# A change to a kernel

A Trainium2 kernel in raw Bass. Each change is traced through the code before it is run; then its result is given, and at the end why.

## The inputs

From the reference program:

~~~python
D_MODEL = 1024
BATCH = 1
SEQ = 256
DEPTH = 2
GRID_W = 64
CTX_LEN = 256
HEAD_DIM = 64
ROPE_THETA = 10000.0
Q_BLOCK = 128
MLA_HEADS = 8
MLA_Q_RANK = 256
MLA_KV_RANK = 128
MLA_NOPE = 64
MLA_ROPE = 32
MLA_V = 64
SWA_HEADS = 8
SWA_KV_HEADS = 2
SWA_GROUP = SWA_HEADS // SWA_KV_HEADS
WINDOW = 128
DIFF_HEADS = D_MODEL // (2 * HEAD_DIM)
D_FF = 2816
ALPHA = (2 * DEPTH) ** 0.25
BETA = (8 * DEPTH) ** -0.25
LN_EPS = 1e-5
RMS_EPS = 1e-6
NEG_INF = -1e30
N_EVEN = (DEPTH + 1) // 2
N_ODD = DEPTH // 2
EVEN_Q_SIZES = (MLA_Q_RANK, SWA_HEADS * HEAD_DIM)
EVEN_KV_SIZES = (MLA_KV_RANK, MLA_ROPE, SWA_KV_HEADS * HEAD_DIM, SWA_KV_HEADS * HEAD_DIM)
EVEN_Q_COLS = sum(EVEN_Q_SIZES)
EVEN_IN = EVEN_Q_COLS + sum(EVEN_KV_SIZES)
EVEN_OUT = MLA_HEADS * MLA_V + SWA_HEADS * HEAD_DIM
DIFF_QK_COLS = DIFF_HEADS * 2 * HEAD_DIM
ODD_IN = 3 * DIFF_QK_COLS
ODD_OUT = DIFF_HEADS * 2 * HEAD_DIM
DEPTH_2 = 1
D_MIX = 2 * D_MODEL
D_SSD = D_MIX // 2
D_SC = D_MIX - D_SSD
CHUNK = 128
def setup_inputs(seed=0):
    out = dict(first_inputs(seed))
    for name, value in second_inputs(seed + 1).items():
        if name != "x":
            out[name + "_2"] = value
    return out
def setup_inputs(seed=0):
    import zlib
    import numpy as np
    out = dict(_drawn_inputs(seed))
    spreads = {}
    factors = {'b_mod': 4.126,
     'ffn_conv_b': 6.977,
     'mla_q_norm': 8.0,
     'mla_w_qb': 3.184,
     'mla_kv_norm': 8.0,
     'swa_sink': 8.0,
     'diff_lam_q1': 3.116,
     'diff_lam_k2': 5.614,
     'diff_subln_g': 35.689,
     'sc_norm_2': 3.288,
     'norm_ffn_2': 2.896,
     'router_group_b_2': 33.216,
     'router_expert_b_2': 3.875,
     'norm_final_2': 22.785}
    for name, (base, spread) in spreads.items():
        noise = np.random.default_rng([zlib.crc32(name.encode()), seed]).standard_normal(out[name].shape)
        drawn = base * np.exp(spread * noise) if base else spread * noise
        out[name] = __import__('jax').numpy.asarray(drawn.astype(out[name].dtype))
    for name, factor in factors.items():
        out[name] = (out[name] * factor).astype(out[name].dtype)
    return out
~~~

## The kernel

This version passes the check below. Parts that the changes do not touch are left out, as marked.

~~~python
import math
from contextlib import ExitStack, nullcontext
import numpy as np
import concourse.bass as bass
from concourse import mybir
F32 = mybir.dt.float32
F32R = mybir.dt.float32r
ALU = mybir.AluOpType
ACT = mybir.ActivationFunctionType
AX = mybir.AxisListType
D = 1024
F = 2816
NF = F // 128
S = 256
NT = 272
# ... lines 16 to 24 left out
ARENA = 16800
# ... lines 26 to 29 left out
    at, n = {}, 0
# ... lines 31 to 39 left out
        at[name] = (n, cols)
# ... lines 41 to 43 left out
    at, n = {}, 0
# ... lines 45 to 50 left out
        at[name] = (n, cols)
        n += cols
    return at, n
def rope_table(dim):
    row = np.repeat(np.arange(S // 64), 64).astype(np.float32)
# ... lines 56 to 72 left out
    at, n = const_layout()
# ... lines 74 to 120 left out
    for half in range(2):
# ... lines 122 to 139 left out
    for half in range(2):
# ... lines 141 to 154 left out
        i, half = divmod(key[2], 2)
# ... lines 156 to 175 left out
        l, half, j = key[1:]
# ... lines 177 to 188 left out
        half, i = key[1:]
# ... lines 190 to 198 left out
    at, n = vec_layout()
# ... lines 200 to 237 left out
    def up(self, name, *key):
        signal = name.split(".")[0]
        assert self.home.setdefault(signal, self.engine) == self.engine, name
        n = self.count[signal] = self.count.get(signal, 0) + 1
        assert self.value.setdefault((name,) + key, n) == n, (name, key)
        return (self.final[signal] if self.final else None), 1
    def at(self, name, *key):
        if not self.final:
            return None, 1
        return self.final[name.split(".")[0]], self.value[(name,) + key]
class Banks:
    def __init__(self):
        self.of = {}
# ... lines 251 to 254 left out
        self.of[key] = self.order.pop(0)
        return self.of[key], self.freed.get(self.of[key])
    def give(self, bank, *mark):
        self.order.append(bank)
        self.freed[bank] = mark
# ... lines 260 to 267 left out
def build(nc, wts, xin, meta, vecs, conds, csts, out):
# ... lines 269 to 272 left out
    with ExitStack() as ctx:
        sb = lambda name, shape: ctx.enter_context(nc.sbuf_tensor(name, shape, F32))
        sem = lambda name: ctx.enter_context(nc.semaphore(name))
        ring = sb("ring", [128, SLOTS * SLOT])
        X = sb("X", [128, 8, 512])
# ... lines 278 to 282 left out
        arena = sb("arena", [128, ARENA])
# ... lines 284 to 291 left out
        small = sb("small", [128, 256])
        MT = sb("MT", [128, 128])
        cond = sb("cond", [128, 114])
        flag = ctx.enter_context(nc.sbuf_tensor("flag", [128, 1], mybir.dt.int32))
        ps = ctx.enter_context(nc.psum_tensor("ps", [128, 8, 512], F32))
# ... lines 297 to 299 left out
        VEC, CST, XIN, META, COND = (s_v, 16), (s_c, 16), (s_x, 16), (s_m, 16), (s_cd, 16)
        marks, banks, over_banks = Marks(), Banks(), Banks()
        up, at = marks.up, marks.at
        def V(name, i=0, n=1):
            return vec[:, vat[name][0] + i:vat[name][0] + i + n]
        def C(name, n=None):
            return cst[:, cat[name][0]:cat[name][0] + (n or cat[name][1])]
        def B(*key):
            return ps[:, banks.of[key], :]
        def bank(e, *key):
            b, freed = banks.take(*key)
            if freed:
                e.wait_ge(*at(*freed))
            return b
        ident = C("ident")
        EPS5, EPS6 = C("eps5"), C("eps6")
        top = [0]
        def area(*shape):
            n = int(np.prod(shape))
            a = arena[:, top[0]:top[0] + n]
            top[0] += n
            assert top[0] <= ARENA, top[0]
            if len(shape) == 1:
                return a
            if len(shape) == 2:
                return a.rearrange("p (a b) -> p a b", a=shape[0])
            return a.rearrange("p (a b c) -> p a b c", a=shape[0], b=shape[1])
# ... lines 327 to 414 left out
        def act_mod(e, l, c):
# ... lines 416 to 418 left out
            if half:
# ... lines 420 to 422 left out
                e.activation(mrow[:, :], B("mod", l, i)[0:4, :], ACT.Copy).then_inc(*up("mrow", l, i))
# ... lines 424 to 443 left out
        def dve_fold(e, tag, l, sc, sh, gname, bname, lg):
            e.wait_ge(*modulation(l, sc // 8))
            e.wait_ge(*modulation(l, sh // 8))
            for s in range(2):
                e.tensor_tensor(fold[:, s, :], V(f"{gname}{lg}", 0, 8), modv[l][:, sc:sc + 8, s], ALU.mult)
                e.tensor_tensor(fold[:, 4 + s, :], V(f"{bname}{lg}", 0, 8), modv[l][:, sc:sc + 8, s],
                                ALU.mult).then_inc(*up("fold.shift", tag, s))
                e.wait_ge(*at("fold.shift", tag, s))
                e.tensor_tensor(fold[:, 2 + s, :], fold[:, 4 + s, :], modv[l][:, sh:sh + 8, s], ALU.add)
            e.tensor_scalar(lnc[:, 0, :], V(f"{gname}{lg}", 0, 8), ALPHA, None, ALU.mult)
# ... lines 454 to 484 stand in the diff
            e.wait_ge(*at("fold", tag))
            for j in range(8):
                hb = N.HB[:, j % 3, :]
                e.wait_ge(*at("scaled", tag, j))
                if j >= 3:
                    e.wait_ge(*at("norm_low", tag, j - 3))
                for s, a, z in halves(n):
                    if not (s and j % 2):
                        t = e.activation(hb[:, a:z], N.T8[:, j, a:z], ACT.Identity, scale=fold[:, s, j:j + 1],
                                         bias=fold[:, 2 + s, j:j + 1])
                t.then_inc(*up("input", tag, j))
                if n == 512 and j % 2:
                    e.wait_ge(*at("scaled.ctx", tag, j))
                e.wait_ge(*at("input", tag, j))
                e.activation(H[0][:, j, :], hb, ACT.Copy).then_inc(*up("norm_high", tag, j))
# ... lines 500 to 517 stand in the diff
            if n == 512:
# ... lines 519 to 525 stand in the diff
                            e.wait_ge(*at("norm_low", tag, j - 3))
                        e.tensor_scalar(N.HB[:, j % 3, 256:512], N.T8[:, j, 256:512], fold[:, 1, j:j + 1],
                                        fold[:, 3, j:j + 1], ALU.mult, ALU.add).then_inc(*up("scaled.ctx", tag, j))
                if j:
                    i = j - 1
                    e.wait_ge(*at("norm_high", tag, i))
# ... lines 532 to 539 stand in the diff
                width = plan[c][1] // nk
                for m in range(mt_per):
                    j = i * mt_per + m
                    b = bank(e, "out", key, j)
                    for k in range(nk):
                        if j == 0:
                            e.wait_ge(*at(*arrive(k)))
                        t = mm3(e, ps[:, b, 0:n], w, slice(width * k + 128 * m, width * k + 128 * m + 128),
# ... lines 548 to 563 stand in the diff
            for i in range(8 // mt_per):
                c = index[key + (i,)]
                dve_low(e, c)
                for m in range(mt_per):
                    j = i * mt_per + m
                    e.wait_ge(*(at("used", c) if m == mt_per - 1 else at("tile", *key, j)))
                    if j == 0:
# ... lines 571 to 581 stand in the diff
        def ffn_parts(n):
            h2 = lambda a: PARTS[:, a * HALF * 512:a * HALF * 512 + HALF * n].rearrange("p (a b) -> p a b", a=HALF)
            return h2(0), h2(1)
        class Ffn:
            def __init__(self, l, n, arrive, tag):
                area(2 * HALF * 512)
                self.l, self.n, self.arrive, self.tag = l, n, arrive, tag
                self.T, self.SG = area(3, n), area(3, n)
        def pe_ffn(e, F_):
            l, n = F_.l, F_.n
# ... lines 592 to 610 left out
        def act_ffn(e, F_, put_off):
            l, n = F_.l, F_.n
            H2 = ffn_parts(n)
            for half in range(2):
                for i in range(HALF):
# ... lines 616 to 622 left out
                    e.activation(F_.T[:, z, :], B("gate", l, f)[:, 0:n], ACT.Identity, scale=V(f"cw{l}", 22 + f),
                                 bias=V(f"cb{l}", f)).then_inc(*up("middle", l, f))
# ... lines 625 to 627 left out
                    e.activation(F_.SG[:, z, :], F_.T[:, z, :], ACT.Silu).then_inc(*up("silu", l, f))
                    e.wait_ge(*at("gated", l, f))
                    if half and i == 0:
                        e.wait_ge(*at("used", index["down", l, 0, 7]))
                    e.activation(H2[0][:, i, :], F_.SG[:, z, :], ACT.Copy).then_inc(*up("part_high", l, f))
                    if put_off:
                        put_off.pop(0)()
                    if l == 0:
                        act_mod(e, 1, f)
# ... lines 637 to 643 stand in the diff
            nh = n // 256
            for half in range(2):
                for i in range(HALF):
                    f = HALF * half + i
# ... lines 648 to 650 left out
                    t3 = F_.T[:, z, :].rearrange("p (s t) -> p s t", s=nh)
                    dve_low(e, c)
                    e.wait_ge(*at("middle", l, f))
                    e.scalar_tensor_tensor(out=t3[:, :, 1:256], in0=g3[:, :, 0:255], scalar=V(f"cw{l}", f),
# ... lines 655 to 660 left out
                    e.tensor_tensor(F_.SG[:, z, :], F_.SG[:, z, :], B("up", l, f)[:, 0:n],
                                    ALU.mult).then_inc(*up("gated", l, f))
                    e.wait_ge(*at("part_high", l, f))
                    e.tensor_tensor(H2[1][:, i, :], F_.SG[:, z, :], H2[0][:, i, :].bitcast(F32),
                                    ALU.subtract).then_inc(*up("part_low", l, f))
# ... lines 666 to 683 left out
        def dve_rope(e, key, dst, rows, cos, sin, TMP):
# ... lines 685 to 695 left out
            e.tensor_tensor(dst[0:rows, 0:256], dst[0:rows, 0:256], tm, ALU.add).then_inc(*up("rope", *key))
# ... lines 697 to 701 left out
        QA, SQ, RS, HT = area(2, 512), area(2, 512), area(512), area(3, 512)
        top[0] = early
# ... lines 704 to 708 left out
        top[0] = 0
        N00 = Norm("n00", 512)
        top[0] = 0
        F0 = Ffn(0, 512, "n00", "n01")
        top[0] = ARENA - 16 * 512
        N01 = Norm("n01", 512)
        top[0] = 0
        Kd, Vd = area(8, 512), area(4, 1024)
        Qd = X[:, :, 256:512]
        TMPD = area(2, 512)
        PD, PAD, PTD = area(2, 2, 512), area(3, 2, 512), area(2, 4, 256)
        P3 = (PD[:, 0, :, :], PD[:, 1, :, :], TMPD)
        SQ1 = area(256)
        OD = parts(8, 256)
        lm, sg = small[:, 96:104], small[:, 104:105]
        top[0] = ARENA - 16 * 256
        N10 = Norm("n10", 256)
        XL = X[:, :, 0:256]
# ... lines 727 to 734 stand in the diff
                pe_mod(e, 0, c)
            pe_mod_end(e)
            c = index["abin", 0]
            w = weights(e, c)
# ... lines 739 to 778 left out
        def act_keep(e, dst, m, name, done, n=512):
            e.wait_ge(*done)
            e.activation(dst, B(*name)[0:m, 0:n], ACT.Copy).then_inc(*up(*name))
# ... lines 782 to 788 left out
        def act_rms(e, name, n, src):
            for m in range(n):
                e.wait_ge(*(at(name, m) if n > 1 else at(name)))
                e.activation(SQ[:, m, :], src(m), ACT.Square).then_inc(*up("squares", name, m))
            e.wait_ge(*at("sums", name))
            e.activation(RS[:, :], B("sums", name), ACT.Sqrt, bias=EPS6, scale=1.0).then_inc(*up("root", name))
            e.wait_ge(*at("unit", name, n - 1))
        def dve_rms(e, name, n, src, gname, dst):
            e.wait_ge(*at("root", name))
            e.reciprocal(RS[:, :], RS[:, :]).then_inc(*up("unit.inverse", name))
            e.wait_ge(*at("unit.inverse", name))
            for m in range(n):
                e.scalar_tensor_tensor(out=dst(m), in0=src(m), scalar=V(gname, m), in1=RS[:, :], op0=ALU.mult,
                                       op1=ALU.mult).then_inc(*up("unit", name, m))
# ... lines 803 to 1055 left out
        def act_scores(e, run, j, job):
# ... lines 1057 to 1061 left out
            for qt in range(2):
# ... lines 1063 to 1068 left out
                e.activation(PA3[z][qt][:, 0:nk], B("scores", run, j, qt)[:, 0:nk], ACT.Exp,
                             bias=nm[:, c0 + qt:c0 + qt + 1], scale=sc,
                             accum_out=sm[:, c0 + qt:c0 + qt + 1]).then_inc(*up("exp", run, j, qt))
            if kind == "swa":
                for qt in range(2):
                    e.activation(es[:, c0 + qt:c0 + qt + 1], V("sink", h), ACT.Exp, bias=nm[:, c0 + qt:c0 + qt + 1],
                                 scale=1.0).then_inc(*up("exp", run, j, 2 + qt))
# ... lines 1076 to 1112 left out
        def pe_values(e, run, j, job):
            kind, h, lat = job
            r, ot, first, second = job_of(job)
# ... lines 1116 to 1126 left out
        def act_values(e, run, j, job):
            r, ot, first, second = job_of(job)
# ... lines 1129 to 1133 left out
        def dve_values(e, run, j, job):
            r, ot, first, second = job_of(job)
# ... lines 1136 to 1257 left out
        def act_diff(e):
# ... lines 1259 to 1269 left out
            e.activation(SQ1[0:8, :], B("head_sums")[0:8, 0:256], ACT.Sqrt, bias=EPS6[0:8, :],
                         scale=1.0).then_inc(*up("root.head"))
# ... lines 1272 to 1294 left out
                e.scalar_tensor_tensor(out=Qd[:, h, :], in0=Qd[:, h, :], scalar=sg, in1=B("spread", h)[:, 0:256],
                                       op0=ALU.mult, op1=ALU.mult).then_inc(*up("od_unit", h))
# ... lines 1297 to 1315 left out
        def act_diff_scores(e, j):
            c0, z = 4 * (j % 3), j % 3
            e.wait_ge(*at("diff_max.shift", j))
            for qt in range(2):
                for a in range(2):
# ... lines 1321 to 1325 left out
                    e.activation(P3[z][:, qt, :] if a else PAD[:, z, qt, :], B("diff_scores", j, i), ACT.Exp,
                                 bias=nm[:, c0 + i:c0 + i + 1], scale=0.125,
                                 accum_out=sm[:, c0 + i:c0 + i + 1]).then_inc(*up("diff_exp", j, i))
        def dve_diff_scale(e, j):
# ... lines 1330 to 1332 left out
            e.reciprocal(rv[:, cols], sm[:, cols]).then_inc(*up("diff_weighed.share", j, 0))
# ... lines 1334 to 1365 left out
        def pe_head_sum(e, h):
            e.wait_ge(*at("diff_exp.square", h))
# ... lines 1368 to 1371 left out
        def act_diff_values(e, h):
# ... lines 1373 to 1375 left out
            e.activation(SQ1, Qd[:, h, :], ACT.Square).then_inc(*up("diff_exp.square", h))
        YP = parts(16, NT)
        top[0] = 0
        ZS, XC, YC, XD = area(8, NT), area(16, NT), area(8, NT), area(3, 1024)
        CBm, EE = area(4, 656), area(3, 656)
        dtr, dab, dtl, dtt, dA, aex = (area(48) for _ in range(6))
        bias6 = area(96)
# ... lines 1383 to 1385 left out
        SG2 = spare[:, 1360:1648].rearrange("p (a b) -> p a b", a=2)
        YS = XC[:, 8:16, :]
        sc_root = spare[:, 1648:1648 + NT]
        sd_root = ZS[:, 7, :]
# ... lines 1390 to 1408 stand in the diff
            for k in range(8):
                e.wait_ge(*at("normed", arrive, k))
                t = e.matmul(ps[0:n, b, 0:NT], V(w, n * k, n), UB8[arrive][:, k, :], start=k == 0, stop=k == 7)
            t.then_inc(*up("tokens", tag))
            banks.give(b, "token.row", tag)
            b = bank(e, "tokens.turned", tag)
            e.wait_ge(*at("token.row", tag))
            for c in range(3):
                o, m = TOFF[c], TLEN[c]
                t = e.transpose(ps[0:m, b, n * c:n * c + n], row[0:n, o:o + m], ident[0:n, 0:n])
            t.then_inc(*up("tokens.turned", tag))
            banks.give(b, "token.sum", tag)
        def dve_token_row(e, tag, n, row):
            e.wait_ge(*at("tokens", tag))
            e.wait_ge(*at("normed", "mix" if tag == "dt" else "ffn", 7))
            e.tensor_copy(row[0:n, :], B("tokens", tag)[0:n, 0:NT]).then_inc(*up("token.row", tag))
# ... lines 1425 to 1435 left out
        def pe_win(e):
            bank(e, "stat", "mix")
            for j in range(8):
                pe_stat(e, "mix", j, ZS)
            for i in range(12):
                c = index["win", i]
                weights(e, c)
                for m in range(2):
                    f = 2 * i + m
                    pe_win_tile(e, c, m, ("win", f))
                    banks.give(banks.of["win", f], *(("gate_z", f) if f < 8 else ("conv_x", f - 8, 2)))
                if i == 1:
                    pe_by_token(e, "dt", "wdt", 16, sc_root, "mix")
        def act_win(e):
# ... lines 1450 to 1456 stand in the diff
            for i in range(12):
                act_high(e, index["win", i])
                for f in (2 * i - 2, 2 * i - 1):
# ... lines 1460 to 1463 left out
        def act_win_tile(e, f):
            if f < 8:
                e.wait_ge(*win_done(f))
                e.activation(ZS[:, f, :], B("win", f)[:, 0:NT], ACT.Silu).then_inc(*up("gate_z", f))
# ... lines 1468 to 1473 left out
            e.activation(CV[:, z, :], B("win", f)[:, 0:NT], ACT.Identity, scale=V("scw", 48 + x),
                         bias=V("scb", x)).then_inc(*up("conv_tap", x))
            e.wait_ge(*at("conv_x", x, 2))
            e.activation(XC[:, x, :], CV[:, z, :], ACT.Silu).then_inc(*up("xc", x))
        def dve_win_tile(e, f):
# ... lines 1479 to 1483 left out
            for i, a in enumerate((2, 1, 0)):
                sft = 3 - a
                if i:
                    e.wait_ge(*at("conv_x", x, i - 1))
# ... lines 1488 to 1497 stand in the diff
                                ALU.subtract).then_inc(*up("u_low", j))
            for i in range(12):
                dve_low(e, index["win", i])
# ... lines 1501 to 1505 left out
        def act_time(e):
# ... lines 1507 to 1509 left out
            e.activation(dab, dab, ACT.Exp, scale=-1.0).then_inc(*up("time", 1))
            e.activation(aex[:, 0:16], V("alog", 0, 16), ACT.Exp)
            e.wait_ge(*at("time", 1))
            e.activation(dtl, dab, ACT.Ln, bias=1.0, scale=1.0).then_inc(*up("time", 2))
# ... lines 1514 to 1529 left out
        def act_sc_tile(e, f):
            x, part = divmod(f, 3)
            if part == 1:
# ... lines 1533 to 1535 left out
                e.activation(CG[:, x % 2, :], B("win", 24 + f)[:, 0:NT], ACT.Copy).then_inc(*up("sc_gate", x))
            elif part == 2:
                e.wait_ge(*at("sc_out", x, 4))
                e.activation(CG[:, x % 2, :], YC[:, x, :], ACT.Square).then_inc(*up("sc_square", x))
# ... lines 1540 to 1569 left out
        def act_sc_root(e, first, last):
# ... lines 1571 to 1573 left out
            e.activation(sc_root[0:16, :], B("sc_sum", first)[0:16, 0:NT], ACT.Sqrt, bias=EPS6[0:16, :],
                         scale=1.0).then_inc(*up("root.sc", first))
# ... lines 1576 to 1665 left out
        def act_head_decay(e, h):
# ... lines 1667 to 1674 left out
            e.activation(EE[:, z, 400:528], b[:, 144:272], ACT.Exp, bias=bc(5, 128),
                         scale=1.0).then_inc(*up("head_exp.far", h))
# ... lines 1677 to 1815 left out
        def act_last_tiles(e):
# ... lines 1817 to 1819 left out
            e.activation(sd_root[0:4, :], B("group_sums")[0:4, 0:NT], ACT.Sqrt, bias=EPS6[0:4, :],
                         scale=1.0).then_inc(*up("root.group"))
# ... lines 1822 to 1826 left out
        def pe_wout(e):
            bank(e, "stat", "ffn")
            for half in (1, 0):
                for i in range(4):
# ... lines 1831 to 1847 left out
                    if half:
                        b = bank(e, "spread.group", i)
                        e.wait_ge(*at("inverse.group"))
                        e.matmul(ps[:, b, 0:NT], ident[0:4, i:i + 1].to_broadcast([4, 128]), sd_root[0:4, :], start=True,
                                 stop=True).then_inc(*up("spread.group", i))
# ... lines 1853 to 1858 left out
        def act_wout(e):
            for half in (1, 0):
                for i in range(4):
                    act_high(e, index["wout", half, i])
                    if half:
                        if i == 0:
                            act_last_tiles(e)
                        for x in (2 * i, 2 * i + 1):
                            e.wait_ge(*at("ys_unit", x))
                            e.activation(YP[0][:, x, :], YS[:, x, :], ACT.Copy).then_inc(*up("ys_high", x))
                    else:
                        for j in (2 * i, 2 * i + 1):
                            e.wait_ge(*at("mixed", 0, j))
                            e.activation(ZS[:, j, :], R[:, j, :], ACT.Square).then_inc(*up("stat_square_act", "ffn", j))
        def dve_wout(e):
            for half in (1, 0):
                for i in range(4):
# ... lines 1876 to 1884 left out
                    if half:
                        e.wait_ge(*at("spread.group", i))
                        for x in (2 * i, 2 * i + 1):
# ... lines 1888 to 1891 left out
                            e.tensor_tensor(YP[1][:, x, :], YS[:, x, :], YP[0][:, x, :].bitcast(F32),
                                            ALU.subtract).then_inc(*up("ys_low", x))
        top[0] = 0
# ... lines 1895 to 1902 left out
        UM = area(8, NT)
        RSTD = area(NT)
        SGE = area(2, 512)
        CNT, CW = area(16), area(16)
        lg, comb, hot, pr = area(3, 20), area(3, 4, 4), area(3, 3, 4), area(3, 4, 4)
        sel, ew, col = area(3, 4), area(3, 4), area(8, 3)
        gm, m1, m2, ex, gs, w1, w2 = (col[:, i, :] for i in range(7))
        gh, h1, h2 = (hot[:, i, :, :] for i in range(3))
        UB8 = {"mix": UB, "ffn": UM}
        over_g = arena[:, 0:4 * NT].rearrange("p (a b) -> p a b", a=4)
        over_c = arena[:, 4 * NT:5 * NT]
        over_s = arena[:, 5 * NT:5 * NT + 12]
        top[0] = 0
# ... lines 1916 to 1921 stand in the diff
            e.tensor_tensor(h, src, over(m), ALU.is_equal).then_inc(*up("route", name, 1))
            e.wait_ge(*at("route", name, 1))
            e.tensor_tensor(h, h, C("rank").unsqueeze(1).to_broadcast([128, 3, 4]), ALU.mult).then_inc(*up("route", name, 2))
            e.wait_ge(*at("route", name, 2))
            e.tensor_reduce(col[:, 7, :], h, AX.X, ALU.max).then_inc(*up("route", name, 3))
# ... lines 1927 to 1929 left out
        def dve_route(e):
            e.memset(lg.rearrange("p a b -> p (a b)"), 0.0).then_inc(*up("route", "zero"))
            e.wait_ge(*at("route", "zero"))
            e.wait_ge(*at("tokens.turned", "ffn"))
            for c in range(3):
                n = TLEN[c]
                t = e.tensor_tensor(lg[0:n, c, :], B("tokens.turned", "ffn")[0:n, 20 * c:20 * c + 20], V("rb", 0, 20)[0:n, :], ALU.add)
            t.then_inc(*up("token.sum", "ffn"))
            e.wait_ge(*at("token.sum", "ffn"))
# ... lines 1939 to 1941 left out
            e.tensor_tensor(ew, gl, over(gm), ALU.subtract).then_inc(*up("route", "group_gap"))
# ... lines 1943 to 1946 left out
            e.tensor_reduce(sel, pr.rearrange("p c g e -> p c e g"), AX.X, ALU.add).then_inc(*up("route", "logits"))
# ... lines 1948 to 1952 left out
            e.tensor_tensor(ex, m2, m1, ALU.subtract).then_inc(*up("route", "gap"))
            e.wait_ge(*at("route_exp.group"))
            e.tensor_reduce(gs, ew, AX.X, ALU.add).then_inc(*up("route", "group_sum"))
# ... lines 1956 to 1959 left out
            e.reciprocal(w1, w1).then_inc(*up("route", "w1"))
# ... lines 1961 to 1964 left out
            e.tensor_tensor(h1, h1, over(w1), ALU.mult).then_inc(*up("route", "scaled"))
            e.wait_ge(*at("route", "scaled"))
# ... lines 1967 to 2077 left out
        def pe_expert_out(e, x):
            z, y = x % 2, x // 4
            bs = [banks.of["ey", y, n] if x % 4 else bank(e, "ey", y, n) for n in range(2)]
            for i in range(2):
# ... lines 2082 to 2085 left out
                for k in range(2 * i, 2 * i + 2):
                    hs = slice(128 * k, 128 * k + 128)
                    first, last = x % 4 == k == 0, x % 4 == k == 3
# ... lines 2089 to 2271 left out
        def dve_over(e):
# ... lines 2273 to 2284 left out
            for x in range(NE):
                e.wait_ge(*at("over_out.spread", x))
                e.tensor_copy(over_c, O("spread", x)[:, 0:NT]).then_inc(*up("over_added.cols", x))
# ... lines 2288 to 2295 left out
                for j in range(8):
                    e.wait_ge(*at("over_out", x, j))
                    e.tensor_tensor(R[:, j, :], R[:, j, :], O("ed", x, j)[:, 0:NT], ALU.add).then_inc(*up("over_added", x, j))
# ... lines 2299 to 2313 left out
        def tensor_program(e):
# ... lines 2315 to 2325 left out
            pe_norm(e, N11)
# ... lines 2327 to 2333 left out
            bank(e, "stat", "fin")
            for j in range(8):
                pe_stat(e, "fin", j, SQF)
        def scalar_program(e):
# ... lines 2338 to 2350 stand in the diff
            for j in range(8):
                e.wait_ge(*at("scaled", "n11", j))
                e.activation(R[:, j, 16:NT], N11.T8[:, j, :], ACT.Identity, bias=V("ln2b1", j),
                             scale=1.0).then_inc(*up("residual", "n11", j))
# ... lines 2355 to 2361 stand in the diff
                act_over(e)
# ... lines 2363 to 2369 stand in the diff
            dve_fold(e, "n00", 0, 32, 24, "ln1g", "ln1b", 0)
            dve_out(e, ("about",), 512, 2, 0, 16, "n00", ("residual", "x"))
            dve_norm(e, N00, X)
            dve_ffn(e, F0, "n00", ("n01", 1, 8, 0, "ln2g", "ln2b", 0))
            dve_norm(e, N01, X)
            dve_diff_inputs(e)
            dve_diff(e)
            dve_fold(e, "n10", 1, 32, 24, "ln1g", "ln1b", 1)
            dve_out(e, ("dout",), 256, 2, 1, 16, "n10", ("residual", "n01"))
            dve_norm(e, N10, XL)
            dve_ffn(e, F1, "n10")
            dve_norm(e, N11, XL, False)
# ... lines 2382 to 2393 stand in the diff
        def sync_program(e):
            for n, (key, c) in enumerate(plan):
                before = [m for m in range(n) if slot_of[m] == slot_of[n]]
                if before:
                    m = before[-1]
                    e.wait_ge(*(at(*whole_free[plan[m][0]]) if whole[m] else at("low", m)))
                elif slot_of[n] >= SLOTS:
# ... lines 2401 to 2403 left out
                if n == 7:
                    e.dma_start(X.rearrange("p a b -> p (a b)"), xin).then_inc(s_x, 16)
# ... lines 2406 to 2410 left out
            for h in range(2):
                e.wait_ge(*at("normed", "fin", 4 * h + 3))
                e.dma_start(out.rearrange("p (j t) -> p j t", j=8)[:, 4 * h:4 * h + 4, :],
                            OUT[:, 4 * h:4 * h + 4, 16:NT]).then_inc(s_out, 16)
# ... lines 2415 to 2420 stand in the diff
            turned_keys.clear()
            act_rows[0] = None
            banks.begin()
# ... lines 2424 to 2430 stand in the diff
        @block.sync
        def _(e):
# ... lines 2433 to 2439 stand in the diff
        @block.vector
        def _(e):
            run("DVE", vector_program, e)
# ... lines 2443 to 2469 left out
~~~

## The check

Each version is built for the chip and then run in the instruction-level simulator with its race detector on. The run must end, and the outputs must be finite and agree with the reference within bounds. A version can fail by a data race, a semaphore race, a deadlock, NaN or inf, wrong values, a read of memory that it has not written, or a refusal by the build. The simulator fills memory that was never written with NaN and refuses most reads of bytes that still belong to an earlier tile.

## Change 1, to the kernel above

~~~diff
--- before.py
+++ after.py
@@ -454,31 +454,69 @@
             e.tensor_scalar(lnc[:, 1, :], V(f"{bname}{lg}", 0, 8), ALPHA, None, ALU.mult).then_inc(*up("fold", tag))
         class Norm:
             def __init__(self, tag, n):
-                self.tag, self.n = tag, n
-                self.SQ, self.T8, self.HB = area(3, n), area(8, n), area(3, n)
-                self.RS, self.SD = area(n), area(n)
-        def pe_mean(e, tag, n, j):
-            e.wait_ge(*at("y", tag, j))
-            t = e.matmul(ps[:, banks.of["mean", tag], 0:n], C("o1024"), X[:, j, 0:n], start=j == 0, stop=j == 7)
+                self.tag, self.n, self.q = tag, n, n // 4
+                self.T8, self.HB, self.DB = area(8, n), area(3, n), area(n)
+                self.SQ = area(3, n)
+                rows = area(4, n // 4)
+                self.SH, self.MU, self.VR, self.RS = (rows[:, i, :] for i in range(4))
+        OWN = 3
+        def pe_sums(e, b, ones, x, q, start, stop):
+            for g in range(4):
+                t = e.matmul(ps[32 * g:32 * g + 32, b, 0:q], C(ones, 32), x[:, q * g:q * g + q], start=start, stop=stop)
+            return t
+        def pe_spread(e, b, x, q):
+            for g in range(4):
+                t = e.matmul(ps[:, b, q * g:q * g + q], ident[:, 32 * g:32 * g + 1].to_broadcast([128, 128]), x,
+                             start=True, stop=True)
+            return t
+        def pe_shift_sums(e, N):
+            b = bank(e, "shift_sums", N.tag)
+            e.wait_ge(*at("y", N.tag, 0))
+            pe_sums(e, b, "o128", X[:, 0, 0:N.n], N.q, True, True).then_inc(*up("moments.shift_sums", N.tag))
+            banks.give(b, "shift_row", N.tag)
+        def pe_shift(e, N):
+            b = bank(e, "shift", N.tag)
+            e.wait_ge(*at("shift_row", N.tag))
+            pe_spread(e, b, N.SH, N.q).then_inc(*up("moments.shift", N.tag))
+            banks.give(b, "center", N.tag, 7)
+            for i in range(2):
+                bank(e, "moment", N.tag, i)
+        def pe_moments(e, N, j):
+            tag, b = N.tag, [banks.of["moment", N.tag, i] for i in range(2)]
+            e.wait_ge(*(at("center", tag, j) if j < 3 else at("y", tag, j)))
+            pe_sums(e, b[0], "o1024", X[:, j, 0:N.n], N.q, j == 0, j == 7).then_inc(*up("moments.first", tag, j))
+            e.wait_ge(*at("square", tag, j))
+            pe_sums(e, b[1], "o1024", N.SQ[:, j % 3, :], N.q, j == 0, j == 7).then_inc(*up("moments", tag, j))
             if j == 7:
-                t.then_inc(*up("mean", tag))
-                banks.give(banks.of["mean", tag], "center", tag, 7)
+                banks.give(b[0], "variance.square", tag)
+                banks.give(b[1], "variance", tag)
         def pe_norm(e, N):
-            b = bank(e, "var", N.tag)
-            for j in range(8):
-                e.wait_ge(*at("square", N.tag, j))
-                e.matmul(ps[:, b, 0:N.n], C("o1024"), N.SQ[:, j % 3, :], start=j == 0,
-                         stop=j == 7).then_inc(*up("var", N.tag, j))
-            banks.give(b, "root.dev", N.tag)
+            b = bank(e, "mean", N.tag)
+            e.wait_ge(*at("variance.mean", N.tag))
+            pe_spread(e, b, N.MU, N.q).then_inc(*up("mean", N.tag))
+            banks.give(b, "scaled.centered", N.tag, OWN - 1)
+            b = bank(e, "mean_again", N.tag)
+            pe_spread(e, b, N.MU, N.q).then_inc(*up("mean.again", N.tag))
+            banks.give(b, "mean_copy", N.tag)
+            b = bank(e, "unit_dev", N.tag)
+            e.wait_ge(*at("variance.inverse", N.tag))
+            pe_spread(e, b, N.RS, N.q).then_inc(*up("mean.unit_dev", N.tag))
+            banks.give(b, "scaled", N.tag, 7)
+        def act_shift(e, N):
+            e.wait_ge(*at("moments.shift_sums", N.tag))
+            e.activation(N.SH, B("shift_sums", N.tag)[:, 0:N.q], ACT.Copy).then_inc(*up("shift_row", N.tag))
+        def act_squares(e, N, j):
+            tag = N.tag
+            e.wait_ge(*(at("center", tag, j) if j < 3 else at("y", tag, j)))
+            if j >= 3:
+                e.wait_ge(*at("moments", tag, j - 3))
+            e.activation(N.SQ[:, j % 3, :], X[:, j, 0:N.n], ACT.Square).then_inc(*up("square", tag, j))
         def act_norm(e, N, y, full=True):
             tag, n = N.tag, N.n
-            for j in range(8):
-                e.wait_ge(*at("center", tag, j))
-                if j >= 3:
-                    e.wait_ge(*at("var", tag, j - 3))
-                e.activation(N.SQ[:, j % 3, :], y[:, j, :], ACT.Square).then_inc(*up("square", tag, j))
-            e.wait_ge(*at("var", tag, 7))
-            e.activation(N.SD, B("var", tag)[:, 0:n], ACT.Sqrt, bias=EPS5, scale=1.0).then_inc(*up("root.dev", tag))
+            e.wait_ge(*at("variance", tag))
+            e.activation(N.VR, N.VR, ACT.Sqrt, bias=EPS5, scale=1.0).then_inc(*up("root.dev", tag))
+            e.wait_ge(*at("mean.again", tag))
+            e.activation(N.DB, B("mean_again", tag)[:, 0:n], ACT.Copy).then_inc(*up("mean_copy", tag))
             if not full:
                 return
             H = parts(8, n)
@@ -500,18 +538,40 @@
         def act_residual(e, N, y, j, nx):
             e.activation(y[:, j, 0:nx], N.T8[:, j, 0:nx], ACT.Identity, scale=lnc[:, 0, j:j + 1],
                          bias=lnc[:, 1, j:j + 1]).then_inc(*up("residual", N.tag, j))
+        def pool_norm(e, N, y):
+            e.wait_ge(*at("mean_copy", N.tag))
+            for j in range(OWN, 8):
+                e.tensor_tensor(y[:, j, :], y[:, j, :], N.DB, ALU.subtract).then_inc(*up("centered", N.tag, j))
+        def dve_shift(e, N, before):
+            e.wait_ge(*at("moments.shift", N.tag))
+            for j in range(8):
+                e.wait_ge(*(at(*before, j) if j > 2 else at("y", N.tag, j)))
+                e.tensor_tensor(X[:, j, 0:N.n], X[:, j, 0:N.n], B("shift", N.tag)[:, 0:N.n],
+                                ALU.subtract).then_inc(*up("center", N.tag, j))
         def dve_norm(e, N, y, full=True):
-            tag, n = N.tag, N.n
+            tag, n, q = N.tag, N.n, N.q
+            e.wait_ge(*at("moments.first", tag, 7))
+            e.tensor_copy(N.MU, B("moment", tag, 0)[:, 0:q]).then_inc(*up("variance.mean", tag))
+            e.wait_ge(*at("variance.mean", tag))
+            e.tensor_tensor(N.RS, N.MU, B("moment", tag, 0)[:, 0:q], ALU.mult).then_inc(*up("variance.square", tag))
+            e.wait_ge(*at("moments", tag, 7))
+            e.wait_ge(*at("variance.square", tag))
+            e.tensor_tensor(N.VR, B("moment", tag, 1)[:, 0:q], N.RS, ALU.subtract).then_inc(*up("variance", tag))
             e.wait_ge(*at("mean", tag))
-            for j in range(8):
+            def own(j):
                 e.tensor_tensor(y[:, j, :], y[:, j, :], B("mean", tag)[:, 0:n],
-                                ALU.subtract).then_inc(*up("center", tag, j))
+                                ALU.subtract).then_inc(*up("scaled.centered", tag, j))
+            own(0)
             e.wait_ge(*at("root.dev", tag))
-            e.reciprocal(N.RS, N.SD).then_inc(*up("scaled.inverse", tag))
-            e.wait_ge(*at("scaled.inverse", tag))
+            e.reciprocal(N.RS, N.VR).then_inc(*up("variance.inverse", tag))
+            for j in range(1, OWN):
+                own(j)
+            e.wait_ge(*at("mean.unit_dev", tag))
+            unit = B("unit_dev", tag)[:, 0:n]
             if not full:
                 for j in range(8):
-                    e.scalar_tensor_tensor(out=N.T8[:, j, :], in0=y[:, j, :], scalar=V("ln2g1", j), in1=N.RS, op0=ALU.mult,
+                    e.wait_ge(*(at("scaled.centered", tag, j) if j < OWN else at("centered", tag, j)))
+                    e.scalar_tensor_tensor(out=N.T8[:, j, :], in0=y[:, j, :], scalar=V("ln2g1", j), in1=unit, op0=ALU.mult,
                                            op1=ALU.mult).then_inc(*up("scaled", tag, j))
                 return
             H = parts(8, n)
@@ -519,7 +579,8 @@
                 e.wait_ge(*at("fold", tag))
             for j in range(9):
                 if j < 8:
-                    e.tensor_tensor(N.T8[:, j, :], y[:, j, :], N.RS, ALU.mult).then_inc(*up("scaled", tag, j))
+                    e.wait_ge(*(at("scaled.centered", tag, j) if j < OWN else at("centered", tag, j)))
+                    e.tensor_tensor(N.T8[:, j, :], y[:, j, :], unit, ALU.mult).then_inc(*up("scaled", tag, j))
                     if n == 512 and j % 2:
                         e.wait_ge(*at("scaled", tag, j))
                         if j >= 3:
@@ -532,8 +593,7 @@
                     e.tensor_tensor(H[1][:, i, :], N.HB[:, i % 3, :], H[0][:, i, :].bitcast(F32),
                                     ALU.subtract).then_inc(*up("norm_low", tag, i))
         def pe_out(e, key, nk, src, arrive, n, mt_per, l, tag, mean=True):
-            if mean:
-                bank(e, "mean", tag)
+            N = NORMS.get(tag) if mean else None
             for i in range(8 // mt_per):
                 c = index[key + (i,)]
                 w = weights(e, c)
@@ -548,16 +608,42 @@
                                 at_k(src, k, slice(0, n)), k, nk)
                     t.then_inc(*(up("used", c) if m == mt_per - 1 else up("tile", *key, j)))
                     banks.give(b, "y", key if not mean else tag, j)
-                    if mean and j:
-                        pe_mean(e, tag, n, j - 1)
+                    if N:
+                        pe_out_sums(e, N, j)
                 if key[0] == "about":
                     pe_mod(e, 0, 20 + i)
             pe_mod_end(e)
-            if mean:
-                pe_mean(e, tag, n, 7)
-        def act_out(e, key, mt_per):
+            if N:
+                pe_moments(e, N, 7)
+        def pe_out_sums(e, N, j):
+            if j == 1:
+                pe_shift_sums(e, N)
+            elif j == 2:
+                pe_shift(e, N)
+            elif j == 3:
+                pe_moments(e, N, 0)
+                pe_moments(e, N, 1)
+            elif j == 4:
+                pe_moments(e, N, 2)
+                pe_moments(e, N, 3)
+            elif j > 4:
+                pe_moments(e, N, j - 1)
+        def act_out_sums(e, N, j):
+            if j == 0:
+                act_shift(e, N)
+            elif j == 2:
+                for i in range(3):
+                    act_squares(e, N, i)
+            elif j > 2:
+                act_squares(e, N, j)
+        def act_out(e, key, mt_per, tag=None):
             for i in range(8 // mt_per):
                 act_high(e, index[key + (i,)])
+                if tag:
+                    for j in range(i * mt_per, i * mt_per + mt_per):
+                        act_out_sums(e, NORMS[tag], j)
+                    if i == 8 // mt_per - 2:
+                        e.activation(small[:, 127:128], EPS5, ACT.Sqrt)
                 if key[0] == "about":
                     act_mod(e, 0, 20 + i)
         def dve_out(e, key, n, mt_per, l, gt, tag, nxt):
@@ -571,11 +657,15 @@
                         e.wait_ge(*modulation(l, gt // 8))
                     if nxt:
                         e.wait_ge(*at(*nxt, j))
+                    if j > 2 and tag in NORMS:
+                        e.wait_ge(*at("center", tag, j))
                     for s, a, z in halves(n):
                         t = e.scalar_tensor_tensor(out=X[:, j, a:z], in0=B("out", key, j)[:, a:z],
                                                    scalar=modv[l][:, gt + j, s:s + 1], in1=X[:, j, a:z], op0=ALU.mult,
                                                    op1=ALU.add)
                     t.then_inc(*up("y", tag, j))
+                    if j == 2 and tag in NORMS:
+                        dve_shift(e, NORMS[tag], nxt)
                 if key[0] == "about":
                     dve_mod(e, 0, 20 + i)
             dve_mod_end(e)
@@ -637,7 +727,7 @@
                 if l == 0 and half:
                     act_mod(e, 1, 22)
                     act_mod(e, 1, 23)
-                act_out(e, ("down", l, half), 1)
+                act_out(e, ("down", l, half), 1, F_.tag if half else None)
         def dve_ffn(e, F_, gt_from, fold_next=None):
             l, n = F_.l, F_.n
             H2 = ffn_parts(n)
@@ -727,8 +817,9 @@
         R = XF[:, 0:8 * NT].rearrange("p (a b) -> p a b", a=8)
         top[0] = 0
         F1 = Ffn(1, 256, "n10", "n11")
-        top[0] = 0
+        top[0] = ARENA - 16 * 256
         N11 = Norm("n11", 256)
+        NORMS = {N.tag: N for N in (N00, N01, N10, N11)}
         def pe_inputs(e):
             e.wait_ge(*at("csr_low"))
             for c in range(8):
@@ -1390,19 +1481,30 @@
         UB = XD.rearrange("p a b -> p (a b)")[:, 0:8 * NT].rearrange("p (a b) -> p a b", a=8)
         def pe_stat(e, tag, j, sq):
             e.wait_ge(*at("stat_square" if tag == "mix" else "stat_square_act", tag, j))
-            t = e.matmul(ps[:, banks.of["stat", tag], 0:NT], C("o1024"), sq[:, j, :], start=j == 0, stop=j == 7)
+            t = pe_sums(e, banks.of["stat", tag], "o1024", sq[:, j, :], NT // 4, j == 0, j == 7)
             if j == 7:
                 t.then_inc(*up("stat", tag))
                 banks.give(banks.of["stat", tag], "root.stat", tag)
-        def act_stat_root(e, tag, rstd):
+                pe_stat_spread(e, tag)
+        def pe_stat_spread(e, tag):
+            b = bank(e, "stat_spread", tag)
+            e.wait_ge(*at("normed.inverse", tag))
+            pe_spread(e, b, STAT_ROWS[tag], NT // 4).then_inc(*up("stat.spread", tag))
+            banks.give(b, "normed", tag, 7)
+        def act_stat_root(e, tag):
             e.wait_ge(*at("stat", tag))
-            e.activation(rstd, B("stat", tag)[:, 0:NT], ACT.Sqrt, bias=EPS6, scale=1.0).then_inc(*up("root.stat", tag))
-        def dve_stat_norm(e, tag, rstd, gname, dst):
+            e.activation(STAT_ROWS[tag], B("stat", tag)[:, 0:NT // 4], ACT.Sqrt, bias=EPS6,
+                         scale=1.0).then_inc(*up("root.stat", tag))
+        def dve_stat_norm(e, tag, gname, dst):
+            row = STAT_ROWS[tag]
             e.wait_ge(*at("root.stat", tag))
-            e.reciprocal(rstd, rstd).then_inc(*up("normed.inverse", tag))
-            e.wait_ge(*at("normed.inverse", tag))
+            e.reciprocal(row, row).then_inc(*up("normed.inverse", tag))
+            if tag == "mix":
+                e.wait_ge(*at("joined"))
+            e.wait_ge(*at("stat.spread", tag))
             for j in range(8):
-                e.scalar_tensor_tensor(out=dst[:, j, :], in0=R[:, j, :], scalar=V(gname, j), in1=rstd, op0=ALU.mult,
+                e.scalar_tensor_tensor(out=dst[:, j, :], in0=R[:, j, :], scalar=V(gname, j),
+                                       in1=B("stat_spread", tag)[:, 0:NT], op0=ALU.mult,
                                        op1=ALU.mult).then_inc(*up("normed", tag, j))
         def pe_by_token(e, tag, w, n, row, arrive):
             b = bank(e, "tokens", tag)
@@ -1450,7 +1552,7 @@
             e.wait_ge(*META)
             e.wait_ge(*at("residual", "n11", 7))
             e.activation(R[:, :, 0:16], MT.rearrange("p (a b) -> p a b", a=8), ACT.Copy).then_inc(*up("joined"))
-            act_stat_root(e, "mix", sc_root)
+            act_stat_root(e, "mix")
             for j in range(8):
                 e.wait_ge(*at("normed", "mix", j))
                 e.activation(YP[0][:, j, :], UB[:, j, :], ACT.Copy).then_inc(*up("u_high", j))
@@ -1488,10 +1590,14 @@
                 e.scalar_tensor_tensor(out=CV[:, z, sft:NT], in0=B("win", f)[:, 0:NT - sft], scalar=V("scw", 16 * a + x),
                                        in1=CV[:, z, sft:NT], op0=ALU.mult, op1=ALU.add).then_inc(*up("conv_x", x, i))
         def dve_win(e):
-            e.wait_ge(*at("joined"))
+            e.wait_ge(*META)
+            meta_tile = MT.rearrange("p (a b) -> p a b", a=8)
+            e.tensor_tensor(ZS[:, :, 0:16], meta_tile, meta_tile, ALU.mult).then_inc(*up("stat_square.meta"))
             for j in range(8):
-                e.tensor_tensor(ZS[:, j, :], R[:, j, :], R[:, j, :], ALU.mult).then_inc(*up("stat_square", "mix", j))
-            dve_stat_norm(e, "mix", sc_root, "nmix", UB)
+                e.wait_ge(*at("residual", "n11", j))
+                e.tensor_tensor(ZS[:, j, 16:NT], R[:, j, 16:NT], R[:, j, 16:NT],
+                                ALU.mult).then_inc(*up("stat_square", "mix", j))
+            dve_stat_norm(e, "mix", "nmix", UB)
             for j in range(8):
                 e.wait_ge(*at("u_high", j))
                 e.tensor_tensor(YP[1][:, j, :], UB[:, j, :], YP[0][:, j, :].bitcast(F32),
@@ -1916,6 +2022,7 @@
         SQF, RSTF, OUT = area(8, NT), area(NT), area(8, NT)
         def over(a, n=4):
             return a.unsqueeze(2).to_broadcast([128, 3, n])
+        STAT_ROWS = {"mix": sc_root[:, 0:NT // 4], "ffn": RSTD[:, 0:NT // 4], "fin": RSTF[:, 0:NT // 4]}
         def dve_first_max(e, src, m, h, name):
             e.tensor_reduce(m, src, AX.X, ALU.max).then_inc(*up("route", name, 0))
             e.wait_ge(*at("route", name, 0))
@@ -2338,13 +2445,13 @@
             e.dma_start(cond[:, :], conds).then_inc(s_cd, 16)
             act_inputs(e)
             act_heads(e)
-            act_out(e, ("about",), 2)
+            act_out(e, ("about",), 2, "n00")
             act_norm(e, N00, X)
             act_ffn(e, F0, [lambda j=j: act_residual(e, N00, X, j, 512) for j in range(8)])
             act_norm(e, N01, X)
             act_diff_inputs(e)
             act_diff(e)
-            act_out(e, ("dout",), 2)
+            act_out(e, ("dout",), 2, "n10")
             act_norm(e, N10, XL)
             act_ffn(e, F1, [lambda j=j: act_residual(e, N10, XL, j, 256) for j in range(8)])
             act_norm(e, N11, XL, False)
@@ -2355,7 +2462,7 @@
             act_win(e)
             act_second_half(e)
             act_wout(e)
-            act_stat_root(e, "ffn", RSTD)
+            act_stat_root(e, "ffn")
             act_gather(e)
             act_experts(e)
             with over_capacity(e, "act"):
@@ -2363,7 +2470,7 @@
             for j in range(8):
                 e.wait_ge(*at("added", 3, j))
                 e.activation(SQF[:, j, :], R[:, j, :], ACT.Square).then_inc(*up("stat_square_act", "fin", j))
-            act_stat_root(e, "fin", RSTF)
+            act_stat_root(e, "fin")
         def vector_program(e):
             dve_inputs(e)
             dve_heads(e)
@@ -2382,12 +2489,12 @@
             dve_win(e)
             dve_second_half(e)
             dve_wout(e)
-            dve_stat_norm(e, "ffn", RSTD, "nffn", UM)
+            dve_stat_norm(e, "ffn", "nffn", UM)
             dve_gather(e)
             dve_experts(e)
             with over_capacity(e, "dve"):
                 dve_over(e)
-            dve_stat_norm(e, "fin", RSTF, "nfin", OUT)
+            dve_stat_norm(e, "fin", "nfin", OUT)
         offs = np.cumsum([0] + [128 * c for _, c in plan])
         whole_free = {("kvb", 0): ("key_tile", 3), ("qb", 0): ("query_tile", 3), ("qb", 1): ("query_tile", 7),
                       ("kvb", 1): ("key_tile", 7)}
@@ -2415,6 +2522,10 @@
             e.wait_ge(s_out, 32)
         def pool_program(e):
             e.dma_start(MT[:, :], meta).then_inc(s_m, 16)
+            pool_norm(e, N00, X)
+            pool_norm(e, N01, X)
+            pool_norm(e, N10, XL)
+            pool_norm(e, N11, XL)
         def run(engine, program, e):
             marks.begin(engine)
             high_at[0] = low_at[0] = 0
@@ -2424,7 +2535,7 @@
             over_banks.begin()
             program(e)
         for engine, program in (("PE", tensor_program), ("ACT", scalar_program), ("DVE", vector_program),
-                                ("SP", sync_program)):
+                                ("POOL", pool_program), ("SP", sync_program)):
             run(engine, program, Count())
         marks.final = {name: sem(name) for name in marks.home}
         block = ctx.enter_context(nc.Block())
@@ -2433,7 +2544,7 @@
             run("SP", sync_program, e)
         @block.gpsimd
         def _(e):
-            pool_program(e)
+            run("POOL", pool_program, e)
         @block.scalar
         def _(e):
             run("ACT", scalar_program, e)
~~~

### Trace

1. The diff in order.
 - `Norm`: fields become T8 (8n), HB (3n), DB (n), SQ (3n) and four rows of n/4 (SH, MU, VR, RS).
 - New PE helpers: `pe_sums`, `pe_spread`, `pe_shift_sums`, `pe_shift`, `pe_moments`, and a new `pe_norm`. Bank keys: shift_sums, shift, moment 0/1, mean, mean_again, unit_dev.
 - `act_shift`, `act_squares`, `act_norm`, `pool_norm`, `dve_shift`, `dve_norm`: the new statistics.
 - `pe_out`, `act_out`, `dve_out`: statistics interleaved with the projection.
 - N11 moves to ARENA-4096; `NORMS` is added.
 - RMS statistics use packed rows of 68, `STAT_ROWS`, and bank `stat_spread`. `dve_win` squares meta apart.
 - Pool becomes a counted program.

2. Space. Old: 3+8+3+1+1 = 16n. New: 8+3+1+3+4/4 = 16n. `ARENA - 16 * 512` = 8608 and `ARENA - 16 * 256` = 12704 still fit exactly.

3. `pe_sums`. Output is `ps[32g:32g+32, b, 0:q]` with `C(ones, 32)`: 32 columns at partitions 0, 32, 64, 96, legal column tiles. Each group owns a quadrant, so start at j=0 clears only its own bits. The Trainium skill's PSUM page states that clearing is per bank and quadrant. All 128 rows are written, so the later product with `ident` meets no unwritten NaN. "o128" is defined in omitted layout lines.

4. `pe_spread`. A broadcast of ident column 32g selects row 32g of x; four outputs fill columns q*g, 4q = n ≤ 512. Each has start=True, which clears bits and not data, and nothing accumulates. Correct.

5. Mathematics. Shift is the mean of tile 0's 128 channels per token. Tiles 0..2 are shifted after y; tiles 3..7 before y adds the projection, since `dve_out` waits `at("center", tag, j)`. All eight lose the same value once, and LayerNorm is invariant. Variance is E[x²]-mu² about a nearby centre, so cancellation is small.

6. Loop with mt_per=2. PE: out 0, out 1, shift_sums (needs y 0); out 2, shift (needs shift_row); out 3, moments 0 and 1; out 4, moments 2 and 3; then moments j-1, and 7 last. ACT: j=0 shift, j=2 squares 0..2, then square j waiting moments j-3. Square 5 needs moments 2 (issued at out 4), square 7 needs moments 4 (issued at out 5). `dve_shift` after y 2 needs PE's shift and, from tile 3 on, the `before` key, a residual issued earlier. No cycle.

7. Loop with mt_per=1 (`down`). Does `act_high(0)`, then `act_shift`, block chunk 1's high part? shift_sums is issued after out 1, which needs chunk 1. If `act_high` stopped at its argument, ACT would wait on itself. Its body is left out; the reset `high_at[0] = low_at[0] = 0` shows a running pointer, compatible with preparing ahead, but the distance is unseen. Later trips need only chunks already named: square 3 needs moments 0 at out 3, and high 3 comes first. This stays an open risk, not a finding.

8. `dve_shift(e, NORMS[tag], nxt)` unpacks nxt. For n00 and n10 it is a residual key. For the second `down` half the call is left out; a None would break the build. X was written by the first half on DVE, and a wait on that y would be a natural key. Not decidable from the print.

9. Banks. For `about`: out0, out1, shift_sums, mod, out2, shift, moment0, moment1 makes eight takes; out3 then reuses out0's bank, freed by y 0. Only moments, and whatever mod holds, persist. The shift bank frees on center 7, which DVE issues before y 3. No exhaustion or cyclic wait.

10. PSUM sharing. DVE reads moment 0 after `moments.first` 7 while PE may write moment 1: different banks. DVE reads mean while ACT reads mean_again: different banks. Every DVE operation has at most one PSUM input (MU with moment 0, moment 1 with RS, y with unit). Pool reads only X and DB in SBUF. Legal.

11. DVE chain. MU write, wait `variance.mean`, RS write, wait `variance.square`, VR write. ACT takes the root in VR; DVE reciprocal overwrites RS after root.dev. PE spreads RS after `variance.inverse`. PE reads MU after `variance.mean`. Closed.

12. Pool against others. `mean_copy` follows `variance`, which follows moments 7, which follows square 7, so PE and ACT have finished reading X. Pool writes tiles 3..7, DVE 0..2, and `scaled` waits `centered` or `scaled.centered` per tile. R for n11 aliases lower X tiles only: R j=5 covers 1376..1632, reaching X tile 3, and its residual waits scaled 5. Closed.

13. Early SQ and row writes. N01.SQ is 14752..16288 and F0 ends at 11264+3072 = 14336: clear. N11.SQ starts at 15776, F1 ends at 12800: clear. N10.SQ and rows overlap PTD and SQ1, but dout's y 0 follows all head outputs and so their reads. N00.SQ starts after `about` y 0, likewise.

14. T8 moved. N10.T8 tile 0 begins at 12704 and F1.SG slot 2 covers 12544..12800. The residual for j=0 is popped at f=0, before silu f=2 on the same ACT queue, which the Trainium skill's PSUM page calls strict FIFO. Closed. N01.T8 is now 8608..12704, and TMPD is 8192..9216: tiles 0 and 1 overlap it where dead SQ used to. Does rope write TMPD before N01's residuals read T8? `act_diff_inputs` is left out, so a data race is possible but unseen. Old T8 (10144..14240) already had to yield to PD and PAD, written later.

15. N11 and mix. N11.T8 at 12704 leaves ZS (0..2176) free for early meta squares, so ZS no longer aliases it. `stat_square.meta` counts 1, mix j counts j+2: the PE wait covers both. R columns 0:16 are read after `joined`. UB sits at 8704..10880, clear of T8.

16. RMS. `pe_stat` at j=7 waits `normed.inverse`. For mix, ACT calls `act_stat_root` before its tile loop and DVE the reciprocal right after its squares: no cycle. sc_root is rewritten by token.row only after normed 7. For fin it is last.

17. Semaphores. Each signal has one home engine: "scaled.centered" goes to scaled (DVE), "centered" to POOL, and "mean.again" to mean (PE). Counts follow program order.

18. Weighing. No printed line proves a fault. The riskiest new access is Pool's in-place write of X, closed by `at("mean_copy", ...)` and `at("centered", tag, j)`. Open in omitted lines: high-part lookahead (deadlock), TMPD over N01.T8 (race), nxt being None (build). The forecast is a pass with those reservations.

Verdict before the run: it passes the check (chance of passing: 66 in 100).

### Result

The version failed with a data race.

~~~text
RaceCondition: Single-core race (core 0)
READ(arena) without proper synchronization with prior op WRITE(parts_49) which is Activation instruction #282, but this READ is only synchronized with Activation instructions through #281.
Prior Instruction I-1444 : ACT Activation wait:S[gated]>=1 out=[dt.float32r@parts_49_set:[[11264, 128], [1, 512]]] in=[dt.float32@arena_set+12800:[[16800, 128], [1, 512]], 0, 1, 0] func=ActivationFunctionType.Copy  update:S[part_high]++1
Current Instruction I-1445 : ACT Activation out=[dt.float32@X_set:[[4096, 128], [1, 512]]] in=[dt.float32@arena_set:[[16800, 128], [1, 512]], dt.float32@lnc_set+8:[[32, 128], [1, 1]], dt.float32@lnc_set:[[32, 128], [1, 1]], 0] func=ActivationFunctionType.Identity  update:S[residual]++1
~~~

## Trying a fix

I-1444 is `part_high` for f = 0: it writes `H2[0][:, 0, :]`, in a tensor with rows of 11264, the size `Ffn` reserves. Its source at `arena` 12800 is `F0.SG`, so that tensor likely lies over `arena` 0..11264. I-1445 is the put-off `residual` 0; it reads 0..512, which `Norm` now gives to `N00.T8` tile 0. The residual runs after the write that destroys its input. Formerly `SQ` filled 0..1536 and `T8` began at 1536, so part i met residual tile i-3, already read. The changed `T8` allocation line removed that lead. A repair must restore three tiles before `T8` without returning `SQ` there, since `N01.SQ` is now written while `down` reads parts. `HB` has the right size, and its swap also takes `N01.T8` off `TMPD`.

~~~diff
--- before.py
+++ after.py
@@ -456,5 +456,5 @@
             def __init__(self, tag, n):
                 self.tag, self.n, self.q = tag, n, n // 4
-                self.T8, self.HB, self.DB = area(8, n), area(3, n), area(n)
+                self.HB, self.T8, self.DB = area(3, n), area(8, n), area(n)
                 self.SQ = area(3, n)
                 rows = area(4, n // 4)
~~~

`N00.T8` returns to 1536..5632: residual j reads tile j+3 before part j+3 overwrites it, and low parts start at 5632. The total stays 16n, and `DB`, `SQ` and the rows do not move. `HB` takes 0..1536, dead after `norm_low` 7, which precedes every `gated` on DVE. `N10.HB` meets SG slot 2 only at f = 2, likely after DVE's convolution. Later norms and left-out diff and mix lines may still hide a fault. Chance of passing: 77 in 100.

The patched version passed the check.

The run confirms the swap: the reported race is gone, and no further fault shows at the bounds checked; the patched version was not run on a chip. It cures the fault by address, adds no wait, and gives up no part of the change. "meets SG slot 2 only at f = 2" is too narrow: later f likely reuse that slot, though the line that sets `z` is left out. The line that places `PARTS` is left out as well, but the message sets a read of `arena` at 0 against a write at the start of `parts_49`, which shows that the two share bytes. The try's "residual j reads tile j+3" is loosely put: residual j reads `T8` tile j, which lies over the columns of part j+3. Its "must restore three tiles" is too strict: by the printed order of the loop, a lead of one tile would also put each read before the part that overwrites it.

## Why change 1 failed

The rule comes from the message: a read of bytes that an earlier instruction wrote must be ordered after that write by a wait or an explicit drain, here even with both on ScalarE. A wait here would silence the race detector and keep wrong data, because the part has replaced the tile the residual needs. A chip issuing this order would likely be harmed as well (not run).

The trace in hindsight. Step 2 added 16n on both sides and checked only the total, not which field had moved to the front. Step 14 followed the moved T8 for N10 and N01, but no step set `N00 = Norm("n00", 512)` beside `F0 = Ffn(0, 512, "n00", "n01")`, though both start at 0. `act_ffn` prints the `part_high` write directly before `put_off.pop(0)()`, and `scalar_program` passes the N00 residuals in that list. With the unnamed `area(2 * HALF * 512)`, that pointed to the overwrite. Step 18's forecast of a pass was wrong, its "riskiest new access" was not the one that failed, and its list of open risks does not hold this one.

Step 14 also closed N10.T8 against F1.SG on strict FIFO alone. Issue order alone does not show that the earlier instruction has completed, and the message rejects a same-engine read after a write ordered only that way; step 14's pair is a write after a read, which the message does not judge. The conclusion may still hold: after the residual at f=0, ACT waits `at("gated", l, f)` for f=1, which follows a later ACT instruction, before the silu of f=2. The message reports nothing there, and the patched version moves N10.T8 to 13472, past SG's end at 12800.

The overlap of N01.T8 with TMPD that step 14 left open is real as addresses (8608 against TMPD's end at 9216). The message does not report it. The patched version has T8 at 10144, clear of TMPD; N01.HB lies there instead, and the run reports no race on it.

To carry over. When a change reorders fields inside an overlaid arena, recompute each field's offset for every instance and compare it with the accesses of every phase that shares its bytes while the field is in use, postponed reads included; an unchanged total shows only that the fields still fit.
